# A change to a kernel

A Trainium2 kernel in Tile. Each change is traced through the code before it is run; then its result is given, and at the end why.

## The inputs

From the reference program:

~~~python
D_MODEL = 1024
BATCH = 1
SEQ = 1024
DEPTH = 2
GRID_W = 64
CTX_LEN = 256
N_EVEN = (DEPTH + 1) // 2
N_ODD = DEPTH // 2
LRU_W = D_MODEL // 2
LRU_HEADS = 8
LRU_HD = LRU_W // LRU_HEADS
LRU_C = 8.0
CONV_W = 4
CONV_LEFT = 2
FFT_W = D_MODEL - LRU_W
FFT_GROUPS = 8
FFT_GD = FFT_W // FFT_GROUPS
AB_IN = 2 * LRU_W + FFT_W
NA_HEADS = 16
NA_HD = D_MODEL // NA_HEADS
NA_KH = 8
NA_KW = 16
FFN_HIDDEN = -(-8 * D_MODEL // (3 * 256)) * 256
EPS = 1e-6
kernel_name = 'hybrid_rglru_fnet_natten_dit_block'
_drawn_inputs = setup_inputs
def setup_inputs(seed: int = 0) -> dict:
    key = jax.random.key(seed)
    ks = jax.random.split(key, 25)
    D, F = D_MODEL, FFN_HIDDEN
    u = jax.random.uniform(ks[20], (N_EVEN, 2, LRU_W), jnp.float32, minval=0.9, maxval=0.999)
    a0 = u ** (1.0 / LRU_C)
    return {
        'x': _normal(ks[0], (BATCH, SEQ, D), 1.0),
        'c': _normal(ks[1], (BATCH, D), 1.0),
        'ctx': _normal(ks[2], (BATCH, CTX_LEN, D), 1.0),
        'c_ctx': _normal(ks[3], (D,), 1.0),
        'w_mod': _normal(ks[4], (DEPTH, D, 6 * D), 0.5 * D ** -0.5),
        'b_mod': _normal(ks[5], (DEPTH, 6 * D), 0.02),
        'g_pre_mix': 1.0 + _normal(ks[6], (DEPTH, D), 0.02),
        'g_post_mix': 1.0 + _normal(ks[7], (DEPTH, D), 0.02),
        'g_pre_ffn': 1.0 + _normal(ks[8], (DEPTH, D), 0.02),
        'g_post_ffn': 1.0 + _normal(ks[9], (DEPTH, D), 0.02),
        'w_ffn_gate': _normal(ks[10], (DEPTH, D, F), D ** -0.5),
        'w_ffn_up': _normal(ks[11], (DEPTH, D, F), D ** -0.5),
        'w_ffn_down': _normal(ks[12], (DEPTH, F, D), F ** -0.5),
        'w_in_ab': _normal(ks[13], (N_EVEN, D, AB_IN), D ** -0.5),
        'conv_w': _normal(ks[14], (N_EVEN, CONV_W, LRU_W), CONV_W ** -0.5),
        'conv_b': _normal(ks[15], (N_EVEN, LRU_W), 0.02),
        'lru_w_a': _normal(ks[16], (N_EVEN, 2, LRU_HEADS, LRU_HD, LRU_HD), LRU_HD ** -0.5),
        'lru_b_a': _normal(ks[17], (N_EVEN, 2, LRU_W), 0.02),
        'lru_w_i': _normal(ks[18], (N_EVEN, 2, LRU_HEADS, LRU_HD, LRU_HD), LRU_HD ** -0.5),
        'lru_b_i': _normal(ks[19], (N_EVEN, 2, LRU_W), 0.02),
        'lru_lam': jnp.log(a0) - jnp.log1p(-a0),
        'w_out_ab': _normal(ks[21], (N_EVEN, LRU_W + FFT_W, D), (LRU_W + FFT_W) ** -0.5),
        'w_qkv_na': _normal(ks[22], (N_ODD, D, 3 * D), D ** -0.5),
        'rpb_na': _normal(ks[23], (N_ODD, NA_HEADS, 2 * NA_KH - 1, 2 * NA_KW - 1), 0.1),
        'w_out_na': _normal(ks[24], (N_ODD, D, D), D ** -0.5),
    }
def setup_inputs(seed=0):
    import zlib
    import numpy as np
    out = dict(_drawn_inputs(seed))
    spreads = {}
    factors = {'g_pre_mix': 6.827,
     'g_post_mix': 6.564,
     'g_pre_ffn': 5.192,
     'g_post_ffn': 7.08,
     'lru_b_a': 8.0,
     'lru_b_i': 8.0,
     'rpb_na': 8.0}
    for name, (base, spread) in spreads.items():
        noise = np.random.default_rng([zlib.crc32(name.encode()), seed]).standard_normal(out[name].shape)
        drawn = base * np.exp(spread * noise) if base else spread * noise
        out[name] = __import__('jax').numpy.asarray(drawn.astype(out[name].dtype))
    for name, factor in factors.items():
        out[name] = (out[name] * factor).astype(out[name].dtype)
    return out
~~~

## The kernel

This version passes the check below. Parts that the changes do not touch are left out, as marked.

~~~python
from contextlib import ExitStack
import numpy as np
import concourse.bass as bass
import concourse.tile as tile
from concourse import mybir
F32 = mybir.dt.float32
F32R = mybir.dt.float32r
BF16 = mybir.dt.bfloat16
AF = mybir.ActivationFunctionType
ALU = mybir.AluOpType
PSUM = bass.MemoryType.PSUM
DRAM = bass.MemoryType.DRAM
P = 128
D = 1024
T = 1024
L = 256
TT = T + L
KD = D // P
NF = 22
HEADS = 16
EPS = 1e-6
NEG = -1e30
SEQ = 'C1o N1o S0 D4 R0e R0o T2e H2e L2e T2o H2o L2o E0e E0o C0e N0e V3 A3'
PREP = 1
# ... lines 25 to 31 stand in the diff
DUS = (1, 2, 2, 1)
DU = 1
# ... lines 34 to 39 stand in the diff
MD = (2, 2)
NS = 10
NX = 4
DWD = 6
DX = (4, 1, 1)
KD1 = 2
KM = 0
DM = 0
PB = 1
# ... lines 49 to 51 left out
TS = 26
SBUF0, SBUF1 = 1, 2
BLOCKS = ((0, 1, 2, 3), (4, 5, 6, 7))
CTX = (-2, -1)
class Ahead:
    def __init__(self, loads, depth, ready=None):
        self.loads, self.depth, self.ready, self.got, self.at, self.done = list(loads), depth, ready, [], 0, 0
    def take(self):
        self.at += 1
        return self[self.at - 1]
    def __getitem__(self, i):
        if self.ready is None:
            self.load(i + self.depth + 1)
        else:
            self.load(i + 1)
            self.finish(i + self.ready + 1)
            self.load(i + self.depth + 1)
        return self.got[i]
    def load(self, n):
        while len(self.got) < min(n, len(self.loads)):
            self.got.append(self.loads[len(self.got)]())
    def run(self, n):
        for i in range(self.at, self.at + n):
            self[i]
        self.finish()
    def finish(self, n=None):
        n = len(self.got) if n is None else min(n, len(self.got))
        while self.done < n:
# ... lines 80 to 90 stand in the diff
        ps = kern.t(kern.pp, [P, 512], F32, "g")
        for q, x in enumerate(xs):
            kern.nc.tensor.transpose(ps[:, q * P:(q + 1) * P], x[:, k * P:(k + 1) * P], kern.ident)
        return ps
    def vectors(self, k):
        return self.kern.G[self.l][self.i][:, 0, k:k + 1], self.kern.mt[self.l][:, 3 * self.i, 0, k:k + 1]
    def modulated(self, ps, k, *dsts):
        scale, bias = self.vectors(k)
        for dst in dsts:
            self.kern.nc.scalar.activation(dst, ps, AF.Identity, bias=bias, scale=scale)
    def first(self, rows):
        for k in range(4):
            self.first_of(rows, k)
    def first_of(self, rows, k):
        kern = self.kern
        nc = kern.nc
        xs = [rows[m] for m in range(4)]
        r = kern.row()
# ... lines 109 to 111 left out
        scale, bias = self.vectors(k)
        u = self.unit("B11", k)
        nc.scalar.activation(c11, ps, AF.Copy, scale=scale)
        self.modulated(ps, k, u[:, 0])
        nc.vector.scalar_tensor_tensor(u[:, 1], c11, bias, u[:, 0].bitcast(F32), op0=ALU.add, op1=ALU.subtract)
        self.modulated(self.turned(xs, k + 4), k + 4, b21)
        u = self.unit("B21", k)
        kern.split(b21, u[:, 0], u[:, 1], "dve")
    def second(self, rows):
        kern = self.kern
        xs = [rows[m] for m in range(4, 8)]
        dve, pool = kern.nc.vector.tensor_tensor, kern.nc.gpsimd.tensor_tensor
        sub = ALU.subtract
        for k in range(4):
            r = self.row()
            b12, b22 = r[:, :512], r[:, 512:]
            u = self.unit("B22", k)
            self.modulated(self.turned(xs, k + 4), k + 4, b22, u[:, 0])
            dve(u[:, 1], b22, u[:, 0].bitcast(F32), op=sub)
            ps = self.turned(xs, k)
            self.modulated(ps, k, b12)
            c11, b21 = self.kept[k]
            r1, r2, r3, r4 = (kern.t(kern.yp, [P, 512], F32, "y", bufs=kern.ny) for _ in range(4))
            kern.nc.vector.scalar_tensor_tensor(r1, ps, self.vectors(k)[0], c11, op0=ALU.mult, op1=sub)
            pool(r3, b22, b12, op=sub)
            dve(r2, b22, r1, op=sub)
            pool(r4, b21, r2, op=sub)
            for n, r, e in (("T1", r1, dve), ("T2", r2, dve), ("T3", r3, pool), ("T4", r4, dve)):
                u = self.unit(n, k)
                kern.nc.scalar.activation(u[:, 0], r, AF.Copy)
                e(u[:, 1], r, u[:, 0].bitcast(F32), op=sub)
class Weights:
    def __init__(self, kern, l, cx):
        self.kern, self.l, self.at, self.extra = kern, l, 0 if cx else 512, None
    def tile(self, tag, n, dt=F32R):
        return self.kern.t(self.kern.uw, [P, 2, n], dt, tag)
    def load(self, f):
        kern = self.kern
        self.f = f
        pool = self.extra if f % 2 and self.extra else kern.uw
        self.raw = [kern.t(pool if n in EX else kern.uw, [P, 1024], F32, n) for n in ("rg", "ru")]
        for i in range(2):
            kern.nc.sync.dma_start(out=self.raw[i], in_=kern.a["w_gu"][self.l, f, i])
    def sums(self):
        rg, ru = self.raw
# ... lines 157 to 159 left out
        pool(rs[3], rg[:, h1], ru[:, h1], op=ALU.subtract)
        pool(rs[1], ru[:, h1], ru[:, h2], op=ALU.add)
        pool(rs[2], rs[1], rg[:, h1], op=ALU.subtract)
        pool(rs[4], rg[:, h2], rs[2], op=ALU.subtract)
    def gate(self):
        u = self.tile("ga", 1024)
        self.kern.split(self.raw[0], u[:, 0], u[:, 1])
        self.ga = u
# ... lines 168 to 172 left out
    def up(self):
        u, b = self.tile("up", 1024), self.at
# ... lines 175 to 177 left out
class Pairs(Weights):
    def load(self, j):
        kern = self.kern
        self.raw = [kern.t(kern.uw, [P, 1024], F32, n) for n in ("rg", "ru")]
        for i in range(2):
            kern.nc.sync.dma_start(out=self.raw[i], in_=kern.a["w_qk"][8 * i + j])
class PostNorm:
    def __init__(self, kern, ms, gains, src, store, fast=False):
        self.kern, self.ms, self.gains, self.src, self.put, self.fast = kern, ms, gains, src, store, fast
        self.ys, self.sss, self.xs = {}, {}, {}
    def load(self, tiles):
        for i in tiles:
            m = self.ms[i]
            x = self.xs[i] = self.kern.xrow(m)
            self.kern.nc.sync.dma_start(out=x, in_=self.src(m))
    def done(self, i, half, c, y=None):
        kern = self.kern
# ... lines 195 to 206 left out
        st = kern.t(kern.small, [P, 1], F32, "ss", bufs=8)
        nc.gpsimd.tensor_tensor(st, ss[:, 0:1], ss[:, 1:2], op=ALU.add)
        r = kern.rstd_of(st)
        x1, x2 = (x[:, 512 * h:512 * h + 512] for h in (1 - half, half))
# ... lines 211 to 213 left out
        add.tensor_tensor(x2, x2, y, op=ALU.add)
        self.put(m, x)
class Keep:
    def __init__(self, done):
        self.done = done
    def load(self, tiles):
        pass
class Kernel:
    def __init__(self, ctx, tc, a, out, dbg=None, stage=99):
        self.ctx, self.tc, self.nc, self.a, self.out = ctx, tc, tc.nc, a, out
        self.dbg = dbg or {}
        self.stage = stage
        self.uid = 0
        self.spl = []
    def pool(self, name, bufs=1, space=None, side=None, stack=None):
        kw = dict(name=name, bufs=bufs)
        if space is not None:
            kw["space"] = space
        if side is not None:
            kw["side"] = side
        if space is not DRAM:
            kw["reuse_waits"] = "tile"
        return (stack or self.ctx).enter_context(self.tc.tile_pool(**kw))
    def t(self, pool, shape, dt=F32, tag=None, bufs=None):
        self.uid += 1
        kw = {"name": f"{tag}_{self.uid}", "tag": tag}
        if bufs is not None:
            kw["bufs"] = bufs
        return pool.tile(list(shape), dt, **kw)
    def open_w(self):
        st = self.w_stack = ExitStack()
        self.wraw = self.pool("wraw", bufs=2, side="right", stack=st)
        self.wsp = self.pool("wsp", bufs=2, side="right", stack=st)
    def unit(self):
        return self.t(self.units, [P, 2, 512], F32R, "u")
    def raw(self):
        return self.t(self.raws, [P, 512], F32, "r")
    def row(self):
        return self.unit().bitcast(F32).rearrange("p q n -> p (q n)")
# ... lines 253 to 255 left out
    def split(self, src, hi, lo, eng="act"):
        nc = self.nc
        i = nc.scalar.activation(hi, src, AF.Copy) if eng == "act" else nc.vector.tensor_copy(hi, src)
        j = nc.vector.tensor_tensor(lo, src, hi.bitcast(F32), op=ALU.subtract)
        self.spl.append((i, j))
    def before(self, first, then):
        info = mybir.DependencyInfo(mybir.DependencyClass.NoSync, mybir.DependencyReason.DATA)
        self.tc.add_manual_dep(then.ins, first.ins.name, info, reason="issue order")
# ... lines 264 to 269 left out
    def wload(self, src, unit=None):
        raw = self.raw()
        self.nc.sync.dma_start(out=raw, in_=src)
        return lambda: self.halves(raw, unit)
    def halves(self, raw, unit=None):
# ... lines 275 to 292 left out
        self.mraw = self.pool("mraw", bufs=n, side="left", stack=self.mraw_stack)
    def setup(self):
        nc, a = self.nc, self.a
        self.t(self.pool("even", side="right"), [P, 8], F32, "even")
        cp = self.const = self.pool("const", side="left")
# ... lines 298 to 323 left out
        self.x2 = {m: self.t(self.dram, [P, D], F32, f"x2_{m}") for m in range(-2, 8)}
# ... lines 325 to 333 left out
        st = {}
# ... lines 335 to 347 left out
        st = {"acc": {}}
# ... lines 349 to 374 left out
    def mod_finish(self, l, g, ps, pp, tag):
        nc, a = self.nc, self.a
        bias = self.t(self.mraw, [P, 512], F32, "mraw")
        nc.sync.dma_start(out=bias, in_=a["bmod"][l, g])
        mr = self.t(self.modp, [P, 512], F32, f"mg{max(g, 1)}")
        nc.vector.tensor_tensor(mr, ps, bias, op=ALU.add)
# ... lines 381 to 383 left out
        src = tp.rearrange("p s (v kk r) -> p v kk s r", v=2, kk=2)
# ... lines 385 to 424 left out
    def mixer(self):
# ... lines 426 to 445 left out
        def unit(k, s):
            _, n, ms, w = segs[s]
            ps = self.t(tp, [P, 512], F32, "t")
            for i, m in enumerate(ms):
                nc.tensor.transpose(ps[:, i * P:(i + 1) * P], xt[m][:, k * P:(k + 1) * P], self.ident)
            u = hT[k, s]
            self.modulate_split(ps, 0, 0, k, ((0, n, w),), (hfp, "hf"), u[:, 0], u[:, 1])
        def quarter(q):
            st = {}
            def step(r):
# ... lines 456 to 459 left out
                for j in range(4):
                    k = 4 * r + j
                    raw = self.t(mrp, [P, 512], F32, "mraw")
                    src = a["w_mod"][0, k * P:(k + 1) * P, 0:2048].rearrange("p (v c) -> p v c", v=2)
# ... lines 464 to 466 left out
            def finish():
# ... lines 468 to 472 left out
                src = pt.rearrange("p (v i) (w r) -> p v i w r", v=2, w=2)
# ... lines 474 to 495 left out
        early = {i: [self.t(z0p, [P, 512], F32, "z", bufs=4) for _ in range(2)] for i in first}
# ... lines 497 to 623 left out
        def lru_unit(ct, d):
# ... lines 625 to 629 left out
            rg = self.t(lp, [P, TT], F32, "gt0")
# ... lines 631 to 680 left out
        mods = [f for g in (1, 2) for f in self.mod_steps(0, g, tp, "t")]
# ... lines 682 to 805 left out
    def tok_block(self, ntile, nk, act, post, mid=None, fillers=(), start=0, every=1, order=None, apart=0, then=None):
        us = Ahead([lambda k=k, half=half: act(k, half) for half in range(2) for k in range(nk)], self.du)
        def mm(ps, i, j, w):
            u = us[j][i // 4]
            c = slice(i % 4 * P, i % 4 * P + P)
            k = j % nk
            self.mm3(ps, (u[:, 0, c], u[:, 1, c]), (w[:, 0], w[:, 1]), k == 0, k == nk - 1)
        for half in range(2):
# ... lines 814 to 829 left out
            for n, i in enumerate(order or range(ntile)):
# ... lines 831 to 837 left out
                if then and half:
                    post.load(order[n + 2:n + 3])
                    if n in then:
                        then[n]()
    def out_proj0(self, store, mid_last, cxp, then):
# ... lines 843 to 845 left out
        def wload(bi, half, k):
            c = slice(512 * half, 512 * half + 512)
            if k < 4:
                return self.wload(a["w_out0"][k * P:(k + 1) * P, c])
            j = k - 4
            if bi and half:
                if j < 3:
                    last[j] = self.t(self.uw, [P, (1, 1, 2)[j], 2, 512], F32, ("rg", "ru", "ga")[j])
                r = last[min(j, 2)][:, j // 3]
            else:
                r = self.unit().bitcast(F32)
            ra, rb = r[:, 0], r[:, 1]
            nc.sync.dma_start(out=ra, in_=a["w_outf"][0, j * P:(j + 1) * P, c])
            nc.sync.dma_start(out=rb, in_=a["w_outf"][1, j * P:(j + 1) * P, c])
            nc.vector.scalar_tensor_tensor(ra, rb, self.fsgw[:, j:j + 1], ra, op0=ALU.mult, op1=ALU.add)
            return lambda: self.halves(ra, bi and half and (lambda: self.t(self.uw, [P, 2, 512], F32R, f"s{k - 3}")))
        self.ws = Ahead([lambda b=b, half=half, k=k: wload(b, half, k) for b in range(2) for half in range(2) for k in range(8)], DW, DS[0])
        for bi, ms in enumerate((BLOCKS[0], BLOCKS[1] + CTX)):
            units = {}
            def act(k, half):
                if k in units:
                    return units[k]
                y = self.y0[k]
                u = self.unit()
                src = y[:, L:TT].rearrange("p (r c) -> p c r", c=64)[:, 8 * ms[0]:8 * ms[0] + 32, :]
                dst = [u[:, q].rearrange("p (c r) -> p c r", r=16) for q in range(2)]
                self.split(src, dst[0], dst[1])
                units[k] = [u]
                if bi:
                    c = self.t(cxp, [P, 2, L], F32R, f"cx{k}")
                    self.split(y[:, :L], c[:, 0], c[:, 1])
                    units[k].append(c)
                return units[k]
            def src(m):
                return a["ctx"][(m + 2) * P:(m + 3) * P, :] if m < 0 else a["xcm"][m * P:(m + 1) * P, :]
            def mid():
                self.ws.finish()
                self.ystack.close()
                self.open_u()
                xc = self.t(self.uw, [P, 2, 1024], F32R, "up").bitcast(F32)
                self.xrow = lambda m: self.row() if m >= 0 else xc[:, m + 2]
                mid_last()
            post = PostNorm(self, ms, gg, src, store, FAST)
            self.tok_block(len(ms), 8, act, post, bi and mid or None, order=bi and (4, 5, 0, 1, 2, 3), apart=8, then=bi and then)
    def open_u(self):
        self.u_stack = ExitStack()
        self.uw = self.pool("uw", side="left", stack=self.u_stack)
        for n in "rg up s2 s3 s1 s4 ga ru".split():
            k = {"rg": 1024, "ru": 1024, "up": 2048, "ga": 2048}.get(n, 1024)
            self.t(self.uw, [P, k], F32, n)
    def open_main(self):
        st = self.main_stack = ExitStack()
        self.pp = self.pool("ps_main", bufs=4, space=PSUM, stack=st)
        self.u2 = ExitStack()
        self.units = self.pool("units", bufs=NU, side="right", stack=self.u2)
    def open_y(self, nx=0, side="left", ny=4):
        self.ny = ny
        st = self.y_stack = ExitStack()
        self.yp = self.pool("y", side=side, stack=st)
        if nx:
            xp = self.pool("x", bufs=nx, side=side, stack=st)
            self.xrow = lambda m: self.t(xp, [P, D], F32, "x")
        else:
            self.xrow = lambda m: self.row()
    def load_scale(self, ms, src):
        xs = {}
        for m in ms:
            x = xs[m] = self.row()
# ... lines 914 to 920 stand in the diff
        def turn(k):
# ... lines 922 to 928 stand in the diff
                + [lambda: load(CTX)] + [lambda k=k: turn(k) for k in range(KD)])
    def ffn_up(self, l, W, T, hd, cx=None, fillers=()):
        nc, pp = self.nc, self.pp
        st = ExitStack()
        tp = self.pool("ut", side="left", stack=st)
        if not cx:
            W.extra = self.pool("ux", side="left", stack=st)
        add, sub = ALU.add, ALU.subtract
        pool, dve = nc.gpsimd.tensor_tensor, nc.vector.tensor_tensor
# ... lines 938 to 945 left out
        def plain(w1, w2):
            ps = self.t(pp, [P, 512], F32, "d")
            for k in range(KD):
                u, at = W.u[w2 if k // 4 else w1]
                c = slice(at + k % 4 * P, at + k % 4 * P + P)
                self.mm3(ps[:, :L], (u[:, 0, c], u[:, 1, c]), (cx[k][:, 0], cx[k][:, 1]), k == 0, k == KD - 1)
            return ps[:, :L]
        late = lambda: None
        for f in range(NF):
            def keep(n, h, f=f):
                if cx:
# ... lines 957 to 960 left out
            more = f + 1 < NF
            if more:
                W.load(f + 1)
            p1 = self.t(tp, [P, 512], F32, "p1", bufs=PB if cx else 2)
            ha = self.t(tp, [P, 512], F32, "ha", bufs=PB if cx else 2)
            hb = self.t(tp, [P, 512], F32, "hb", bufs=1 if cx else 2)
            ua, ub = (self.t(tp, [P, 512], F32, n) for n in ("ua", "ub"))
            ps = prod("A11", "B11", "d")
            nc.scalar.activation(p1, ps, AF.Copy)
            ps = prod("A12", "B21", "d")
            dve(ha, ps, p1, op=add)
            late()
            nc.scalar.activation(ha, ha, AF.Silu)
            if cx:
                pg = plain("A11", "A12")
                hc = self.t(tp, [P, L], F32, "hc", bufs=2)
                nc.scalar.activation(hc, pg, AF.Silu)
# ... lines 978 to 982 left out
            p5 = prod("S1", "T1", "d")
            dve(ub, p5, ub, op=add)
# ... lines 985 to 988 left out
            dve(ua, ps, p1, op=add)
# ... lines 990 to 992 left out
            dve(hb, p5, ua, op=add)
            pool(hb, hb, ub, op=ALU.mult)
            if cx or f % 2:
# ... lines 996 to 1000 left out
            if not cx:
                if f % 2:
                    ha0, s3 = even
                    dve(s3, hb, s3, op=sub)
                    keep("S2", s3)
                    dve(ha0, s3, ha0, op=add)
# ... lines 1007 to 1009 left out
                def late(f=f, ha=ha, hb=hb, ub=ub, keep=keep):
                    if f % 2:
                        dve(ub, ha, s3, op=sub)
# ... lines 1013 to 1016 left out
            if cx:
                pu = plain("A21", "A22")
                dve(hc, pu, hc, op=ALU.mult)
                nc.sync.dma_start(out=hd[NF // 2 + f // 4][:, f % 4 * L:f % 4 * L + L], in_=hc)
            if more:
                W.up()
            if fillers:
                fillers.pop(0)()
        late()
# ... lines 1026 to 1036 stand in the diff
        h = Ahead([lambda b=b, i=i: load(b, i) for b in range(2) for i in range(NF // 2)], DH)
        hc = Ahead([lambda i=i: loadc(i) for i in range((NF + 3) // 4)], 1)
        for b, ms in enumerate(blocks):
            if b and between:
                between()
            def act(k, half, b=b, ms=ms):
                u = [self.unit()]
                with self.tc.issue_after(self.last[0].ins) if b + half + k == 0 else ExitStack():
                    self.split(h[NF // 2 * b + k // 2][:, k % 2], u[0][:, 0], u[0][:, 1])
                if len(ms) > 4:
                    u.append(self.unit())
# ... lines 1048 to 1054 stand in the diff
        wp = self.pool("wd", side="right", stack=st)
        up = self.pool("sp", bufs=NS, side="left", stack=st)
        cp = self.pool("c", side="left", stack=st)
        xp = self.pool("x", bufs=NX, side="left", stack=st)
        add, sub = ALU.add, ALU.subtract
        pool, dve = nc.gpsimd.tensor_tensor, nc.vector.tensor_tensor
        self.xrow = lambda m: self.t(xp, [P, D], F32, "x")
        unit, self.unit = self.unit, lambda: self.t(up, [P, 2, 512], F32R, "u")
        K = NF // 2
        w = {}
        def wload(r, c, k):
            u = w[r, c, k] = self.t(wp, [P, 512], F32, f"w{r}{c}{k}")
            o = (2 * k + r) * P
            nc.sync.dma_start(out=u, in_=self.a["w_down"][l, o:o + P, 512 * c:512 * c + 512])
# ... lines 1069 to 1072 left out
        def ahead(n):
            p, k = divmod(n, K)
            need = (n + 1, K + 2 * k + 2, 3 * K + k + 1)[p] if p < 3 else 4 * K
            while loads and 4 * K - len(loads) < need + DWD:
                wload(*loads.pop(0))
# ... lines 1078 to 1082 left out
        def wsplit(n):
            p, k = divmod(n, K)
            _, r, c = prods[p]
            return self.halves(w[r, c, k])
        xs = Ahead([lambda n=n: xload(n) for n in range(7 * K)], DX[0], DX[1])
        ws = Ahead([lambda n=n: wsplit(n) for n in range(7 * K)], DX[2])
        with self.tc.high_priority(HP):
            ahead(0)
            xs.load(DX[0])
            if HS:
                self.spl = []
                xs.finish(HS)
                ws.load(HS)
# ... lines 1096 to 1098 left out
        p1, c11, p5, u4 = ([self.t(cp, [P, 512], F32, f"{n}{i}") for i in range(4)] for n in ("p1", "c11", "p5", "u4"))
        gg = []
        posts = [PostNorm(self, ms, gg, src, store, True) for ms in BLOCKS]
        def combine(p, i, ps):
            if p == 0:
                nc.scalar.activation(p1[i], ps, AF.Copy)
            elif p == 1:
                dve(c11[i], ps, p1[i], op=add)
                posts[0].done(i, 0, c11[i], c11[i])
            elif p == 2:
                nc.scalar.activation(p5[i], ps, AF.Copy)
            elif p == 3:
                dve(p1[i], ps, p1[i], op=add)
                dve(u4[i], p1[i], p5[i], op=add)
# ... lines 1113 to 1115 left out
            elif p == 5:
                dve(p1[i], ps, p1[i], op=add)
                dve(p5[i], p1[i], p5[i], op=add)
                posts[1].done(i, 1, p5[i], p5[i])
            else:
                dve(p1[i], ps, p1[i], op=add)
                posts[1].done(i, 0, p1[i])
        def mm(ps, i, u, v, k):
            c = slice(i * P, i * P + P)
            self.mm3(ps, (u[:, 0, c], u[:, 1, c]), (v[:, 0], v[:, 1]), k == 0, k == K - 1)
        for p in range(7):
            ps = [self.t(pp, [P, 512], F32, "dg"[p % 2]) for _ in range(4)]
            n0 = p * K
            apart = KD1 if p == 6 else KM
            if p in (4, 6):
                posts[p // 6].load(range(4))
            kept = []
            for k in range(K):
                ahead(n0 + k)
                if n0 + k == 2:
                    gg.append(self.gain_rows(l, 2, 0, cp, pp, "g"))
                u, v = xs.take(), ws.take()
# ... lines 1138 to 1140 left out
                if k < K - apart:
                    for i in range(4):
                        mm(ps[i], i, u, v, k)
                else:
                    kept.append((u, v))
            for i in range(4):
                for z, (u, v) in enumerate(kept):
                    mm(ps[i], i, u, v, K - apart + z)
                combine(p, i, ps[i])
        st.close()
        self.unit = unit
    def value_loads(self, unit, s1):
# ... lines 1153 to 1155 left out
        def src(r, c, k):
            return w[(4 * r + k) * P:(4 * r + k + 1) * P, 2048 + 512 * c:2560 + 512 * c]
        def raw(r, c, k):
            u = self.raw()
            self.nc.sync.dma_start(out=u, in_=src(r, c, k))
            return u
        def later(u):
            return lambda: self.halves(u, unit)
        def sum1(k):
            a, b = raw(0, 1, k), raw(1, 1, k)
            pool(s1(k), a, b, op=add)
            return later(s1(k))
        def sum2(k):
            a = raw(0, 0, k)
            pool(s1(k), s1(k), a, op=sub)
            return later(s1(k))
        def sum4(k):
            a = raw(1, 0, k)
            pool(a, a, s1(k), op=sub)
            return later(a)
        def sum3(k):
# ... lines 1177 to 1190 stand in the diff
            v = c.rearrange("p (z c) -> p z c", c=64)
            nc.scalar.activation(hi, v, AF.Copy)
            nc.vector.tensor_tensor(lo, v, hi.bitcast(F32), op=ALU.subtract)
            nc.sync.dma_start(out=self.vd[:, m + 2, half].rearrange("p z c -> p (z c)"),
                              in_=u.bitcast(F32).rearrange("p z c -> p (z c)"))
        def mm(ps, u, w, start, stop):
            for i, p in enumerate(ps):
                c = slice(i * P, i * P + P)
                self.mm3(p, (u[:, 0, c], u[:, 1, c]), (w[:, 0], w[:, 1]), start, stop)
# ... lines 1200 to 1205 stand in the diff
                w = self.ws.take()
                mm(d, tb.u[("B11", "B21")[r], k], w, k == 0, k == 3)
                mm(g, cx[4 * r + k], w, r == 0 and k == 0, r == 1 and k == 3)
# ... lines 1209 to 1226 stand in the diff
                mm(ps, tb.u[name, k], self.ws.take(), k == 0, k == 3)
            return enumerate(ps)
        pool = nc.gpsimd.tensor_tensor
        for i, ps in product("g", "T1"):
            nc.scalar.activation(p5[i], ps, AF.Copy)
        u4 = [self.t(vp, [P, 512], F32, "y", bufs=self.ny) for _ in range(4)]
        for i, ps in product("d", "T2"):
            dve(p1[i], ps, p1[i], op=add)
            pool(u4[i], p1[i], p5[i], op=add)
        for i, ps in product("g", "B22"):
            dve(u4[i], ps, u4[i], op=add)
            put(4 + i, 0, u4[i])
        for i, ps in product("d", "T3"):
            dve(p1[i], ps, p1[i], op=add)
            pool(p5[i], p1[i], p5[i], op=add)
            put(4 + i, 1, p5[i])
        for i, ps in product("g", "T4"):
            dve(p1[i], ps, p1[i], op=add)
            put(i, 1, p1[i])
    def queries_and_keys(self, W, T, cx):
        nc, pp = self.nc, self.pp
        st = ExitStack()
        tp = self.pool("qt", side="left", stack=st)
        add = ALU.add
        pool, dve = nc.gpsimd.tensor_tensor, nc.vector.tensor_tensor
        def put(c, scale, dst):
            n = c.shape[-1]
            u = self.t(tp, [P, 2, 512], F32R, "qo", bufs=2)
            nc.scalar.activation(u[:, 0, :n], c, AF.Copy, scale=scale)
            nc.vector.scalar_tensor_tensor(u[:, 1, :n], c, scale, u[:, 0, :n].bitcast(F32), op0=ALU.mult, op1=ALU.subtract)
            nc.sync.dma_start(out=dst, in_=u[:, :, :n].bitcast(F32))
# ... lines 1258 to 1265 left out
        for j in range(8):
            q, kt = self.qd[j], self.kd[j]
            more = j < 7
            if more:
                W.load(j + 1)
            p1, ha, hb, ua, ub = (self.t(tp, [P, 512], F32, n) for n in ("p1", "ha", "hb", "ua", "ub"))
            ps = prod("A11", "B11", "d")
            nc.scalar.activation(p1, ps, AF.Copy)
            ps = prod("A12", "B21", "d")
            dve(ha, ps, p1, op=add)
            put(ha, 0.125, q[:, :, 0:512])
# ... lines 1277 to 1281 left out
            p5 = prod("S1", "T1", "d")
            dve(ub, p5, ub, op=add)
# ... lines 1284 to 1287 left out
            dve(ua, ps, p1, op=add)
            pool(ub, ub, ua, op=add)
            put(ub, 0.125, q[:, :, 512:])
            dve(ua, p7, ua, op=add)
            dve(hb, p5, ua, op=add)
            put(hb, 1.0, kt[:, :, L + 512:])
            ps = prod("A22", "T4", "g")
            dve(ua, ps, ua, op=add)
            put(ua, 1.0, kt[:, :, L:L + 512])
            ps = self.t(pp, [P, 512], F32, "d")
            for k in range(KD):
                u, at = W.u["A22" if k // 4 else "A21"]
                c = slice(at + k % 4 * P, at + k % 4 * P + P)
                self.mm3(ps[:, :L], (u[:, 0, c], u[:, 1, c]), (cx[k][:, 0], cx[k][:, 1]), k == 0, k == KD - 1)
            put(ps[:, :L], 1.0, kt[:, :, 0:L])
            if more:
                W.up()
        st.close()
    def attention(self):
        nc, a = self.nc, self.a
        st = ExitStack()
        def pin(i):
            self.tc.keep_in_program_order(i)
            return i
        self.kst = ExitStack()
        op_ = self.pool("oT", side="left", stack=self.kst)
        self.oT = [self.t(op_, [P, T], F32, f"oT{j}") for j in range(8)]
        sps = self.pool("ps_s", bufs=1, space=PSUM, stack=st)
# ... lines 1316 to 1322 stand in the diff
        for b in bint:
            nc.gpsimd.memset(b[:, 0:256], 0.0)
            nc.gpsimd.memset(b[:, 640:896], 0.0)
        nc.gpsimd.memset(bedge[0][:, 256:512], 0.0)
        nc.gpsimd.memset(bedge[1][:, 0:256], 0.0)
        sc = self.t(sps, [P, 1536], F32, "s")
        pts = []
        for i in range(2):
            pt = [self.t(ptp, [P, 6, 256], F32R, f"pt{i}{q}") for q in range(2)]
# ... lines 1332 to 1336 left out
        def prep(h):
# ... lines 1338 to 1340 left out
            kt = self.t(kd, [P, TT], F32, "kd")
            qt = self.t(qd, [P, 2, T], F32, "qd")
            for e in range(2):
                nc.sync.dma_start(out=kt[64 * e:64 * e + 64, :], in_=self.kd[j][own, e, :])
                nc.sync.dma_start(out=qt[64 * e:64 * e + 64, :, :], in_=self.qd[j][own, :, :])
# ... lines 1346 to 1355 left out
        def scores(n):
            h, i = divmod(n, 8)
            kt, qt, _ = heads[h]
            def local(i, at):
                ta, tb = max(i - 1, 0), min(i + 1, 7)
                nl = (tb - ta + 1) * P
                at = at - nl if at == 512 else at
                for q in range(2):
                    pin(nc.tensor.matmul(sc[:, at:at + nl], qt[:, q, i * P:(i + 1) * P], kt[:, L + ta * P:L + ta * P + nl],
                                     start=(q == 0), stop=(q == 1)))
            local(i, 512)
            for e in range(2):
                for q in range(2):
                    pin(nc.tensor.matmul(sc[:, 512 + L * e:512 + L * e + L], qt[:, q, (i + e) * P:(i + e + 1) * P], kt[:, 0:L],
                                     start=(q == 0), stop=(q == 1)))
            local(i + 1, 1024)
        live, pt_of, pos = {}, {}, {}
        def max_of(n):
# ... lines 1374 to 1378 left out
            w = nl + L
            ps = sc[:, 512 - nl:512 + L] if i % 2 == 0 else sc[:, 768:1024 + nl]
            bias = bedge[0] if i == 0 else bedge[1] if i == 7 else bi[:, 256:896] if i % 2 == 0 else bi[:, 0:640]
# ... lines 1382 to 1384 left out
            pin(nc.vector.tensor_tensor_reduce(out=s[:, :w], in0=ps, in1=bias[:, :w], op0=ALU.add, op1=ALU.min, scale=-1.0,
                                               scalar=3e38, accum_out=mx))
            live[n] = (s[:, :w], mx, sm, nl)
        def exp_of(n):
            s, mx, sm, _ = live[n]
            pin(nc.scalar.activation(s, s, AF.Exp, scale=-1.0, bias=mx, accum_out=sm))
# ... lines 1391 to 1393 left out
        def normal_of(n):
            s, _, sm, nl = live[n]
            pin(nc.gpsimd.tensor_tensor(s, s, sm.to_broadcast([P, nl + L]), op=ALU.mult))
        def turn(n):
            h, i = divmod(n, 8)
            pb, half = divmod(i, 2)
            pt = pt_of[n // 2] = pts[n // 2 % 2]
            s, _, _, nl = live.pop(n)
            tp = self.t(tps, [P, 5, P], F32, "pt")
            cx = [nl, nl + P] if half == 0 else [0, P]
            loc = [q * P + (L if half else 0) for q in range(nl // P)]
            if half == 0 and nl == 384:
                order, i0 = loc[0:1] + cx + loc[1:], 0
            else:
                order, i0 = cx + loc, 1
# ... lines 1409 to 1428 left out
        def rows(p):
# ... lines 1430 to 1441 left out
        def add(p):
            own, _ = rows(p)
# ... lines 1444 to 1462 left out
        st.close()
    def out_proj1(self, src, store, mid_last, then):
        gg = [self.gain_rows(1, 1, 0, self.yp, self.pp, "g")]
        self.ws = Ahead(self.wrows(self.a["w_out1"], 0, 8) * 2, DW, DS[2])
        for bi, ms in enumerate(BLOCKS):
            units = {}
            def act(k, half, ms=ms, units=units):
                if k not in units:
                    u = self.unit()
                    units[k] = [u]
                    self.split(self.oT[k][:, ms[0] * P:ms[0] * P + 512], u[:, 0], u[:, 1])
                return units[k]
            self.tok_block(len(ms), 8, act, PostNorm(self, ms, gg, src, store, FAST),
                           mid_last if bi else None, order=bi and range(4), apart=8, then=bi and then)
    def run(self):
# ... lines 1478 to 1480 left out
        self.raws = self.pool("raws", bufs=NR, side="right")
        self.open_main()
        cst = ExitStack()
        cp = self.pool("cx", side="right", stack=cst)
        self.open_y(side="right", ny=6)
        x1, x2, x3 = (lambda m: self.x1[m]), (lambda m: self.x2[m]), (lambda m: self.x3[m])
        cx, rows = [], {}
        def normed(m, apart=False):
            x = rows[m]
            if apart:
                rows[m] = self.row()
            self.norm_scale(x, rows[m])
        def first0():
            self.ws.run(8)
            for m in range(4):
                normed(m)
            tb.first(rows)
        def then0():
            W.load(0)
            W.sums()
            W.gate()
        def ctx0():
            for m in CTX:
                self.norm_scale(rows[m], rows[m])
            for k in range(KD):
                ps = self.t(self.pp, [P, 512], F32, "g")
                for z, m in enumerate(CTX):
                    nc.tensor.transpose(ps[:, z * P:(z + 1) * P], rows[m][:, k * P:(k + 1) * P], self.ident)
                u = self.t(cp, [P, 2, L], F32R, f"cx{k}")
                self.modulate_split(ps, 0, 1, k, ((0, L, 1),), (self.yp, "y"), u[:, 0], u[:, 1])
                cx.append(u)
        def store1(m, x):
            nc.sync.dma_start(out=self.x1[m], in_=x)
            rows[m] = x
        tb = Blocks(self, 0)
        W = Weights(self, 0, True)
        self.du = DUS[0]
        self.out_proj0(store1, first0, cp, {0: then0, 1: ctx0, 2: lambda: normed(4), 3: lambda: normed(5), 4: lambda: normed(6)})
        normed(7, True)
        W.splits()
        W.up()
        tb.second(rows)
        self.y_stack.close()
        hd = [self.t(self.dram, [P, 2, T], F32, f"hd{i}") for i in range(NF // 2)]
        hd += [self.t(self.dram, [P, 4 * L], F32, f"hc{i}") for i in range((NF + 3) // 4)]
        self.open_mraw(2)
        mods = [f for g in range(3) for f in self.mod_steps_dve(1, g, self.pp, "g", (0, 1) if g == 0 else (0,))]
        self.ffn_up(0, W, tb, hd, cx, mods[:9])
# ... lines 1529 to 1539 stand in the diff
        cx = []
        self.vd = self.t(self.dram, [P, 10, 2, 4, 256], F32, "vd")
        self.qd = [self.t(self.dram, [P, 2, T], F32, f"qd{j}") for j in range(8)]
        self.kd = [self.t(self.dram, [P, 2, TT], F32, f"kd{j}") for j in range(8)]
        def store2(m, x):
            nc.sync.dma_start(out=self.x2[m], in_=x)
# ... lines 1546 to 1553 stand in the diff
        s1 = {}
        def s1_of(k):
# ... lines 1556 to 1576 stand in the diff
        W.gate()
        W.splits()
        W.up()
        self.queries_and_keys(W, tb, cx)
# ... lines 1581 to 1586 stand in the diff
        self.open_y(6, side="right")
        tb = Blocks(self, 1)
        W = Weights(self, 1, False)
        rows.clear()
        def mid2():
            self.ws.run(8)
            for m in range(4):
                normed(m)
            tb.first(rows)
            self.kst.close()
            self.open_u()
        def then2():
            W.load(0)
            W.sums()
            W.gate()
        def store3(m, x):
            getattr(nc, STQ).dma_start(out=self.x3[m], in_=x)
            rows[m] = x
        self.du = DUS[2]
        self.out_proj1(x2, store3, mid2, {0: lambda: (then2(), normed(4)), 1: lambda: normed(5), 2: lambda: normed(6)})
        normed(7, True)
        W.splits()
        W.up()
        tb.second(rows)
        self.y_stack.close()
        hd = {(n, i): self.t(self.dram, [P, 2, 512], F32, f"h{n}{i}") for n in ("A11", "A12", "A22", "S1", "S2", "S3", "S4")
              for i in range((NF + 3) // 4)}
        self.ffn_up(1, W, tb, hd, None)
        self.u_stack.close()
        self.u2.close()
# ... lines 1617 to 1619 left out
        self.main_stack.close()
def dft_tables():
    def cs(n, rows, cols, scale):
        m = (np.arange(rows)[:, None] * np.arange(cols)[None, :]) % n
        ang = 2.0 * np.pi * m / n
        return (np.cos(ang) * scale).astype(np.float32), (np.sin(ang) * scale).astype(np.float32)
    cx, sx = cs(1024, 512, 512, 1.0 / 256.0)
# ... lines 1627 to 1632 left out
    return cx, sx, cc, sc, xd
def fourier_order():
    return [(g, j, True) for g in range(8) for j in range(33)] + [(g, j, False) for g in range(8) for j in range(1, 32)]
def prep(x, c, ctx, c_ctx, w_mod, b_mod, g_pre_mix, g_post_mix, g_pre_ffn, g_post_ffn, w_ffn_gate, w_ffn_up, w_ffn_down,
# ... lines 1637 to 1642 left out
    o["cc"] = np.stack([np.asarray(c)[0], np.asarray(c_ctx)]).reshape(2, KD, P).transpose(2, 1, 0)
# ... lines 1644 to 1655 left out
    o["gpre"] = np.stack([np.asarray(g_pre_mix), np.asarray(g_pre_ffn)], 1).reshape(2, 2, KD, P).transpose(3, 0, 1, 2)
# ... lines 1657 to 1667 left out
    cp = np.concatenate([np.asarray(conv_w)[0], np.asarray(conv_b)], 0)
# ... lines 1669 to 1682 left out
    order = fourier_order()
# ... lines 1684 to 1737 left out
~~~

## The check

Each version is built for the chip and then run in the instruction-level simulator with its race detector on. The run must end, and the outputs must be finite and agree with the reference within bounds. A version can fail by a data race, a semaphore race, a deadlock, NaN or inf, wrong values, a read of memory that it has not written, or a refusal by the build. The simulator fills memory that was never written with NaN and refuses most reads of bytes that still belong to an earlier tile. Tile gives a tile its slot at its first write; tiles of one tag take their slots in the order in which the code first writes them, while other ready work may be reordered; a deadlock over slots is found when the kernel is built.

## Change 1, to the kernel above

~~~diff
--- before.py
+++ after.py
@@ -25,7 +25,7 @@
 HIPRI = 600
 SBUFS = 6
 ORDER = 'qd kd bias s ot vd pt'
-ASIDE = 'left'
+ASIDE = ("qd", "kd", "bias")
 NU = 28
 DW = 4
 DS = (1, 2, 1, 1)
@@ -34,6 +34,7 @@
 DH = 2
 NR = 4
 KL = 8
+KL0 = 3
 EX = ("ru",)
 HP = 600
 HS = 1
@@ -80,11 +81,11 @@
             self.got[self.done] = self.got[self.done]()
             self.done += 1
 class Blocks:
-    def __init__(self, kern, l, i=1, row=None):
+    def __init__(self, kern, l, i=1, row=None, early=None):
         self.kern, self.l, self.i, self.u, self.kept = kern, l, i, {}, []
-        self.row = row or kern.row
+        self.row, self.early = row or kern.row, early or kern.unit
     def unit(self, name, k):
-        u = self.u[name, k] = self.kern.unit()
+        u = self.u[name, k] = self.early() if name in ("B11", "B21") else self.kern.unit()
         return u
     def turned(self, xs, k):
         kern = self.kern
@@ -914,7 +915,7 @@
             self.nc.sync.dma_start(out=x, in_=src(m))
             self.norm_scale(x, x)
         return xs
-    def turn_steps(self, tb, rows, src, cx, cp):
+    def turn_steps(self, tb, rows, src, cx, vp):
         nc = self.nc
         def load(ms):
             rows.update(self.load_scale(ms, src))
@@ -922,7 +923,7 @@
             ps = self.t(self.pp, [P, 512], F32, "g")
             for z, m in enumerate(CTX):
                 nc.tensor.transpose(ps[:, z * P:(z + 1) * P], rows[m][:, k * P:(k + 1) * P], self.ident)
-            u = self.t(cp, [P, 2, L], F32R, f"cx{k}")
+            u = self.t(vp["cx"], [P, 2, L], F32R, f"cx{k}")
             self.modulate_split(ps, 1, 0, k, ((0, L, 1),), None, u[:, 0], u[:, 1])
             cx.append(u)
         return ([lambda: load(BLOCKS[0])] + [lambda k=k: tb.first_of(rows, k) for k in range(4)]
@@ -1026,11 +1027,11 @@
         st.close()
     def ffn_down(self, l, blocks, hd, src, store, gg, fillers=((), ()), start=(0, 0), every=(1, 1), between=None):
         def load(b, i):
-            h = self.unit().bitcast(F32)
+            h = self.hunit().bitcast(F32) if b == 0 else self.unit().bitcast(F32)
             self.nc.sync.dma_start(out=h, in_=hd[i][:, :, 512 * b:512 * b + 512])
             return h
         def loadc(i):
-            h = self.row()
+            h = self.hunit().bitcast(F32).rearrange("p q n -> p (q n)")
             n = min(4, NF - 4 * i) * L
             self.nc.sync.dma_start(out=h[:, :n], in_=hd[NF // 2 + i][:, :n])
             return h
@@ -1048,7 +1049,7 @@
                     self.split(hc[k // 4][:, k % 4 * L:k % 4 * L + L], u[1][:, 0, :L], u[1][:, 1, :L])
                 return u
             self.tok_block(len(ms), NF, act, PostNorm(self, ms, gg, src, store, b == 1 and l == 1), None, fillers[b], start[b], every[b],
-                           order=b and l and range(4), apart=KL)
+                           order=b and range(4), apart=KL if l else KL0)
     def ffn_down1(self, l, hd, src, store):
         nc, pp = self.nc, self.pp
         st = ExitStack()
@@ -1177,14 +1178,14 @@
             a, b = raw(0, 0, k), raw(0, 1, k)
             pool(a, a, b, op=sub)
             return later(a)
-        plain = [lambda r=r, c=c, k=k: self.wload(src(r, c, k), unit) for c in range(2) for r in range(2) for k in range(4)]
+        plain = [lambda r=r, c=c, k=k: self.wload(src(r, c, k), unit) for c in (1, 0) for r in range(2) for k in range(4)]
         sums = [lambda f=f, k=k: f(k) for f in (sum1, sum2, sum4, sum3) for k in range(4)]
         return plain + sums + [lambda k=k: self.wload(src(1, 1, k), unit) for k in range(4)]
     def values_of(self, vp, tb, rows, cx):
         nc, pp = self.nc, self.pp
         dve = nc.vector.tensor_tensor
         add = ALU.add
-        p1, p5 = ([self.t(vp, [P, 512], F32, f"{n}{i}") for i in range(4)] for n in ("p", "q"))
+        p5, p1 = ([self.t(vp, [P, 512], F32, f"{n}{i}") for i in range(4)] for n in ("q", "p"))
         def put(m, half, c):
             u = self.t(vp, [P, 2, 512], F32R, "vo", bufs=2).rearrange("p q (z c) -> p (q z) c", c=P)
             hi, lo = u[:, :, :64], u[:, :, 64:]
@@ -1200,6 +1201,12 @@
         def banks(tag, n=4):
             return [self.t(pp, [P, 512], F32, tag) for _ in range(n)]
         g = banks("g", 2)
+        for k in range(KD):
+            mm(g, cx[k], self.ws.take(), k == 0, k == KD - 1)
+        for i, m in enumerate(CTX):
+            put(m, 1, g[i])
+        tb.second(rows)
+        g = banks("g", 2)
         for r in range(2):
             d = banks("d")
             for k in range(4):
@@ -1209,18 +1216,12 @@
             if r == 0:
                 for i in range(4):
                     nc.scalar.activation(p1[i], d[i], AF.Copy)
-                tb.second(rows)
         for i in range(4):
             c = self.t(vp, [P, 512], F32, "y", bufs=self.ny)
             dve(c, d[i], p1[i], op=add)
             put(i, 0, c)
         for i, m in enumerate(CTX):
             put(m, 0, g[i])
-        g = banks("g", 2)
-        for k in range(KD):
-            mm(g, cx[k], self.ws.take(), k == 0, k == KD - 1)
-        for i, m in enumerate(CTX):
-            put(m, 1, g[i])
         def product(tag, name):
             ps = banks(tag)
             for k in range(4):
@@ -1316,7 +1317,7 @@
         tps = self.pool("ps_pt", bufs=2, space=PSUM, stack=st)
         ops = self.pool("ps_o", bufs=1, space=PSUM, stack=st)
         size = {"qd": 2, "kd": 2, "ot": 2, "vd": 2, "s": SBUFS}
-        pools = {n: self.pool(n, bufs=size.get(n, 1), side=ASIDE, stack=st) for n in ORDER.split()}
+        pools = {n: self.pool(n, bufs=size.get(n, 1), side="right" if n in ASIDE else "left", stack=st) for n in ORDER.split()}
         ptp, vd, bp, sp, ot, kd, qd = (pools[n] for n in ("pt", "vd", "bias", "s", "ot", "kd", "qd"))
         bint = [self.t(bp, [P, 896], F32, f"bi{i}") for i in range(2)]
         bedge = [self.t(bp, [P, 512], F32, f"be{e}") for e in range(2)]
@@ -1529,11 +1530,15 @@
         self.mraw_stack.close()
         self.u_stack.close()
         cst.close()
+        self.u2.close()
+        fst = ExitStack()
+        early = self.pool("early", bufs=8, side="right", stack=fst)
+        self.u2 = ExitStack()
+        self.units = self.pool("units", bufs=NU - 8, side="right", stack=self.u2)
         self.open_y(6, ny=6)
         self.open_mraw()
         gg = [self.gain_rows(0, 2, w, self.yp, self.pp, "g") for w in range(2)]
         cst = ExitStack()
-        cp = self.pool("cxq", side="right", stack=cst)
         vst = ExitStack()
         vp = {}
         rows.clear()
@@ -1546,8 +1551,13 @@
             if m >= 4:
                 rows[m] = self.row()
                 self.norm_scale(x, rows[m])
+        hst = ExitStack()
+        hp = self.pool("hrow", bufs=5, side="left", stack=hst)
+        self.hunit = lambda: self.t(hp, [P, 2, 512], F32R, "u")
         def between():
+            hst.close()
             self.mraw_stack.close()
+            vp["cx"] = self.pool("cxq", side="right", stack=cst)
             vp["u"] = self.pool("vu", bufs=4, side="right", stack=vst)
         def vrow():
             return self.t(vp["v"], [P, 1024], F32, "s1", bufs=2)
@@ -1556,21 +1566,24 @@
             if k // 2 not in s1:
                 s1[k // 2] = vrow()
             return s1[k // 2][:, 512 * (k % 2):512 * (k % 2) + 512]
-        tb = Blocks(self, 1, 0, vrow)
+        tb = Blocks(self, 1, 0, vrow, lambda: self.t(early, [P, 2, 512], F32R, "u"))
         down = self.wrows(self.a["w_down"][0], 0, NF)
         self.ws = Ahead(down * 2 + self.value_loads(lambda: self.t(vp["u"], [P, 2, 512], F32R, "u"), s1_of), DW, DS[1])
         self.du = DUS[1]
         self.ffn_down(0, (BLOCKS[0] + CTX, BLOCKS[1]), hd, x1, store2, gg,
-                      (mods[9:], self.turn_steps(tb, rows, x2, cx, cp)), (0, TS), (2, 1), between)
+                      (mods[9:], self.turn_steps(tb, rows, x2, cx, vp)), (0, TS), (2, 1), between)
         self.y_stack.close()
         self.u_stack = ExitStack()
         vp["v"] = self.yp = self.pool("v", side="left", stack=self.u_stack)
         vrow()
+        self.t(vp["v"], [P, 512], F32, "y", bufs=self.ny)
         self.values_of(vp["v"], tb, rows, cx)
         self.u_stack.close()
         vst.close()
         self.u_stack = ExitStack()
         self.uw = self.pool("uq", side="left", stack=self.u_stack)
+        for n in "rg ru ga s4 s1 s3 s2 up".split():
+            self.t(self.uw, [P, 2048 if n in ("ga", "up") else 1024], F32, n)
         W = Pairs(self, 1, True)
         W.load(0)
         W.sums()
@@ -1581,6 +1594,7 @@
         self.u_stack.close()
         cst.close()
         self.u2.close()
+        fst.close()
         self.main_stack.close()
         self.attention()
         self.open_main()
~~~

### Trace

1. The hunks, in order.
- `ASIDE`: string to tuple of pool names.
- `KL0 = 3`: new constant.
- `Blocks`: units "B11", "B21" come from `early()`.
- `turn_steps`: `cx{k}` tiles come from `vp["cx"]`.
- `ffn_down`: block 0 `h` and all `hc` come from `hunit`; block 1 of layer 0 gets `order=range(4)`; `apart` becomes 3 when `l == 0`.
- `value_loads`: column half 1 is loaded before half 0.
- `values_of`: tags `q` declared before `p`; the context product for half 1 and `tb.second(rows)` move to the top; PSUM tag "g".
- `attention`: `qd`, `kd`, `bias` go to the right side.
- `run`: `units` is closed and reopened as `early` (8) plus `units` (20); `hrow` (5 slots, left); `cxq` opens in `between`; unwritten declarations of "y" and the `uq` tags; `fst.close()`.

2. Does the weight stream match its consumers? New `plain`: entries 0-7 are c=1 (r=0 k=0..3, r=1 k=0..3), entries 8-15 are c=0. The moved loop takes 8: trip 0 pairs `cx[0]` with rows 0:128, columns 2560:3072; trip 4 pairs `cx[4]` with rows 512:640; trip 7 pairs `cx[7]` with rows 896:1024; the result goes to `put(m, 1, ...)`. The r loop then takes c=0 with `cx[4 * r + k]` and "B11"/"B21", stored as half 0. The sums start at entry 16 as before. Indices agree.

3. Can "s1" deadlock? The tag has `bufs=2` and serves `s1_of` (2 rows, live from `sum1` to `sum4`) and `tb.second` (4 rows through `vrow`). With `DW = 4` the stream loads up to index i+4. The take of entry 7 loads entry 11, still plain. `tb.second` is therefore traced before `sum1` (entry 16, loaded at the take of entry 12). Its rows rotate: k=0 slot 0, k=1 slot 1, k=2 slot 0, k=3 slot 1, each freed by its own `pool(r3, b22, b12, ...)`, `dve(r2, ...)` and the "B22" low half. The `s1` rows follow. No cycle forms here.

4. PSUM tag "g", 4 slots. The two context banks are freed by `put(m, 1, g[i])`, which needs only "vo" slots. `tb.second` then turns 8 tiles, each freed by `modulated`, and for the four of `turned(xs, k)` by the `r1` op too. The second `g` pair is first written afterwards. Each tile is its own bank and each group opens with `start`: `k == 0`, and `r == 0 and k == 0`. Accumulation is sound.

5. Count of `early`: `first_of` makes one "B11" and one "B21" per k, k=0..3, so 8 tiles in 8 slots, all live through `queries_and_keys`; `fst.close()` follows it. Exactly full, no rotation.

6. Is closing `self.u2` after `ffn_up(0, ...)` safe? The old `tb.u` units were last read in `ffn_up`; `rows.clear()` drops old rows; `tb` is rebuilt; `hd` is in DRAM. `self.ws` is rebuilt from `wrows`. No printed line reads an old unit afterwards.

7. Pool order. Right: `early`, `units`, then in `between` `cxq`, `vu`; closed `vu`, `cxq`, `units`, `early`: last in, first out. Left: `y`, `mraw`, `hrow`; `between` closes `hrow`, then `mraw`. `vp["cx"]` is read only inside `turn(k)`, a filler of block 1, after `between()` sets it.

8. Is `hrow` used after `hst.close()`? `h` has 22 entries, 11 per block, `DH = 2`. `h[8]` loads entries up to 10; `h[9]` and `h[10]` prefetch entries 11 and 12, which have b=1 and come from `self.unit()`. All b=0 entries are loaded in block 0. `hc` has 6 entries, read only under `len(ms) > 4`, which is block 0 (6 tiles); depth 1 completes them at `hc[4]`. Both are finished with `hrow` before `between`.

9. Are 5 `hrow` slots enough? `act(k, half)` reads `h[k // 2]` and `hc[k // 4]` for both halves, and `Ahead.got` returns the same tile on the second visit unless the list is reset. The printed `act` has no cache, and `tok_block` calls it for `half in range(2)`, `k in range(22)`. In half 1, `act(0, 1)` reads `h[0]` again, the tile loaded in half 0, since `load` only appends while `len(self.got) < n`. So `h[0]` is released only after half 1, k=1.

10. Follow that by hand. First writes to tag "u" of `hrow` in code order: `h[0]` access loads h0, h1, h2 (slots 0-2); `hc[0]` access loads hc0, hc1 (slots 3-4). At k=2, `h[1]` loads h3, the sixth tile. It needs a released slot. h0, h1, h2 are released only after the half 1 splits at k=1, 3, 5; hc0 after half 1 k=3; hc1 after half 1 k=7. Block 0 needs 11 + 6 = 17 tiles live across the half boundary.

11. Does the constant of the passing code agree with this count? Before the change these 17 came from `units` with `NU = 28`, leaving 11 for splits and 2 prefetched entries. That fits, so the passing code does not contradict the count. Line 1048 stands in the diff as the `hc` split, then `return u`; lines 1026-1054 are all printed, so `ffn_down` holds no reload.

12. Can reordering break the wait? Half 1's `act(0, 1)` and `act(1, 1)` read only h0 and hc0, already loaded, and would free h0 if run early. But each first writes `self.unit()` tiles, tag "u" of `units`, and tiles of one tag are first written in code order. The half 1 units come after the half 0 units for k=6 and 7, whose first write is the split of h3. So h3's load waits for a slot, every slot waits for a half 1 split, that split waits behind the k=6 split, and that waits for h3. This is a cycle.

13. Could left-out lines avoid it? Lines 814-837 of `tok_block` are left out, but `us` is printed: index `half * nk + k`, loaded in list order by `Ahead`. All 44 `act` calls are traced in that order whatever the consumer does. Both halves produce output columns over all 22 k, so all are needed.

14. Remaining places. `apart=3` and `order=range(4)` act in left-out lines 814-837. The unwritten declarations receive no slot. Attention's sides depend on pool sizes that cannot be totalled. During `ffn_down` SBUF grows by `hrow`, 5 x 4 KiB = 20 KiB, in block 0 while `cxq`, 8 x 2 KiB = 16 KiB, is deferred; the full total cannot be formed. `units` with 20 slots in `values_of` holds 4 rows, up to 8 kept rows and the 20 units of "B22", "T1".."T4", at 4 per name, live to the end: 20 units plus rows exceeds 20 if rows are still live, since `rows[4..7]` are read at k=3 while 16 units already exist and `kept` rows add more. At k=3: 15 earlier units, "B22" makes 16, 4 rows make 20, and the kept row of k=3 needs one more if line 108's `kern.row()` supplies it, giving 21. This is a second likely slot deadlock.

15. Weighing. Indices, banks and pool lifetimes close in steps 2-8. Steps 9-13 show a slot cycle on `hrow` that holds on every schedule and comes first in the program; step 14 points the same way. The forecast is a deadlock over slots, found when the kernel is built.

Verdict before the run: it deadlocks (chance of passing: 22 in 100).

### Result

The version deadlocked.

~~~text
DeadlockException: Deadlock detected!
Tile u_1503_8590 (needed by I-8591, InstDMACopy from kernel.py::1031) is waiting for a slot of tag 'u' of pool 'hrow' (bufs=5); all of that tag's slots are held by u_1494_8568, u_1495_8570, u_1496_8572, u_1498_8577, u_1499_8579.
Tile r_1561_8865 (needed by I-8866, InstDMACopy from kernel.py::273) is waiting for a slot of tag 'r' of pool 'raws' (bufs=4); all of that tag's slots are held by r_1532_8716, r_1536_8745, r_1547_8791, r_1551_8820.
Tile x_1900_10725 (needed by I-10726, InstDMACopy from kernel.py::193) is waiting for a slot of tag 'x' of pool 'x' (bufs=6); all of that tag's slots are held by x_1671_9431, x_1672_9433, x_1673_9435, x_1674_9437, x_1675_9439, x_1676_9441.
Tile acc_1714_9624 (needed by I-9625, InstTensorScalarPtr from kernel.py::359) is waiting for a slot of tag 'acc' of pool 'mraw' (bufs=2); all of that tag's slots are held by acc_1639_9297, acc_1689_9482.
Tile mraw_1717_9632 (needed by I-9633, InstDMACopy from kernel.py::331) is waiting for a slot of tag 'mraw' of pool 'mraw' (bufs=3); all of that tag's slots are held by mraw_1713_9622, mraw_1715_9626, mraw_1716_9629.
If the tiles on a line above must be live at the same time, raise bufs= for their tag or give some of them another tag.
  line 1747, in kernel: with _tile.TileContext(nc) as tc, ExitStack() as ctx:
~~~

## Trying a fix

Step 10 found this: u_1503 is h3, its load at line 1031; u_1494 to u_1496 are h0 to h2, u_1498 and u_1499 are hc0 and hc1. The repair tried here holds 17 tiles across the halves: six `hc` in idle `early`, five `h` in `hrow`, six in `units`.

~~~diff
--- before.py
+++ after.py
@@ -1028,9 +1028,9 @@
     def ffn_down(self, l, blocks, hd, src, store, gg, fillers=((), ()), start=(0, 0), every=(1, 1), between=None):
         def load(b, i):
-            h = self.hunit().bitcast(F32) if b == 0 else self.unit().bitcast(F32)
+            h = self.hunit().bitcast(F32) if b == 0 and i < 5 else self.unit().bitcast(F32)
             self.nc.sync.dma_start(out=h, in_=hd[i][:, :, 512 * b:512 * b + 512])
             return h
         def loadc(i):
-            h = self.hunit().bitcast(F32).rearrange("p q n -> p (q n)")
+            h = self.cunit().bitcast(F32).rearrange("p q n -> p (q n)")
             n = min(4, NF - 4 * i) * L
             self.nc.sync.dma_start(out=h[:, :n], in_=hd[NF // 2 + i][:, :n])
@@ -1555,4 +1555,5 @@
         hp = self.pool("hrow", bufs=5, side="left", stack=hst)
         self.hunit = lambda: self.t(hp, [P, 2, 512], F32R, "u")
+        self.cunit = lambda: self.t(early, [P, 2, 512], F32R, "u")
         def between():
             hst.close()
~~~

In block 0 `units` holds six `h`, two prefetched ones, six split tiles and likely three weight tiles: 17 of 20. `hrow` holds exactly five and `early` six of eight, all free before "B11" needs them. No pool grows. Block 1 likely peaks near 20 slots, and `order=range(4)` with `KL0 = 3` may hold more tiles in left-out lines. Attention's pool sides are untested. These hidden places weigh against a cure of the first fault that looks sound. Chance of passing: 66 in 100.

The patched version passed the check.

The check confirms the cure: the 17 tiles have slots across both halves and the build finds no deadlock, though the version was not run on a chip. The patch adds no explicit dependency, though the "B11" and "B21" tiles now take their slots in `early` after the `hc` tiles. It gives up part of the move to `hrow`: six `h` tiles of block 0 go back to `units`, and `early` is lent to `hc`. The three weight tiles and the block 1 peak were guesses at left-out lines. The printed code shows no further place to mend.

## Why change 1 failed

Tile's rule decides the case: tiles of one tag are first written in code order, so half 1 splits, the only releases, cannot overtake earlier `units` tiles that wait on a blocked load. `act` indexes `h` and `hc` without `half`, and `Ahead` loads each entry once. Before the change, `units` with `NU = 28` gave these long-lived tiles room.

On a chip. The build stops while the instructions are being ordered, so no program exists and nothing reaches a chip.

The trace in hindsight. The forecast was right. Steps 9, 10 and 12 decided it.

Step 14 is false twice. "Up to 8 kept rows": `first_of` prints one `kern.row()` per k, so the printed lines give 4. "Giving 21 ... a second likely slot deadlock": `turned(xs, 3)` needs only a "g" bank, not the "B22" unit, so `rows[4..7]` can be released first, and `kept[3]` is last read by `r4`, before "T4". The 20 units fit 20 slots. Step 15's "step 14 points the same way" falls with it. The patched version leaves `values_of` and `second` unchanged and passes.

Step 14's remarks on `apart`, `order` and space rested on left-out lines. The patched version keeps them, with `hrow` still 20 KiB, which settles those doubts for the check.

To carry over. When prefetched tiles move from a large shared pool to a small one, find each tile's last read, including a second pass that reuses the cached tile, and count the tiles live at once against `bufs`. Before calling a count in code order a slot deadlock, show that the releasing reads really wait on the blocked tile.
